# A change to a kernel

A Trainium2 kernel in raw Bass for eight cores. Each change is traced through the code before it is run; then its result is given, and at the end why.

## The inputs

From the reference program:

~~~python
D_MODEL = 2048
BATCH = 4
SEQ = 4096
DEPTH = 1
MIX_WIDTH = D_MODEL
POOL_WIDTH = MIX_WIDTH // 2
LRU_WIDTH = MIX_WIDTH - POOL_WIDTH
POOL_WINDOWS = (2, 4, 8, 16)
N_POOL_GROUPS = len(POOL_WINDOWS)
POOL_GROUP = POOL_WIDTH // N_POOL_GROUPS
LRU_HEADS = 8
LRU_HEAD_DIM = LRU_WIDTH // LRU_HEADS
CONV_WIDTH = 4
LRU_C = 8.0
N_MEM = 256
XATTN_HEADS = 4
XATTN_HEAD_DIM = D_MODEL // XATTN_HEADS
D_FF = 4 * D_MODEL
LN_EPS = 1e-5
DEEPNORM_ALPHA = (2.0 * DEPTH) ** 0.25
DEEPNORM_BETA = (8.0 * DEPTH) ** -0.25
def setup_inputs(seed: int = 0) -> dict:
    key = jax.random.key(seed)
    ks = jax.random.split(key, 32)
    f32 = jnp.float32
    def nrm(k, shape, scale):
        return jax.random.normal(k, shape, f32) * scale
    L = DEPTH
    u = jax.random.uniform(ks[10], (L, LRU_WIDTH), f32, 0.9, 0.999)
    s = u ** (1.0 / LRU_C)
    lam = jnp.log(s) - jnp.log1p(-s)
    return {
        "x": nrm(ks[0], (BATCH, SEQ, D_MODEL), 1.0),
        "mem": nrm(ks[1], (BATCH, N_MEM, D_MODEL), 1.0),
        "w_in": nrm(ks[2], (L, D_MODEL, POOL_WIDTH + 2 * LRU_WIDTH), D_MODEL ** -0.5),
        "conv_w": nrm(ks[3], (L, CONV_WIDTH, LRU_WIDTH), CONV_WIDTH ** -0.5),
        "conv_b": nrm(ks[4], (L, LRU_WIDTH), 0.01),
        "w_a": nrm(ks[5], (L, LRU_HEADS, LRU_HEAD_DIM, LRU_HEAD_DIM), LRU_HEAD_DIM ** -0.5),
        "b_a": nrm(ks[6], (L, LRU_HEADS, LRU_HEAD_DIM), 0.01),
        "w_x": nrm(ks[7], (L, LRU_HEADS, LRU_HEAD_DIM, LRU_HEAD_DIM), LRU_HEAD_DIM ** -0.5),
        "b_x": nrm(ks[8], (L, LRU_HEADS, LRU_HEAD_DIM), 0.01),
        "lru_lambda": lam,
        "w_pool": nrm(ks[11], (L, N_POOL_GROUPS, POOL_GROUP, POOL_GROUP), POOL_GROUP ** -0.5),
        "b_pool": nrm(ks[12], (L, N_POOL_GROUPS, POOL_GROUP), 0.01),
        "pool_scale": 1.0 + nrm(ks[13], (L, POOL_WIDTH), 0.1),
        "w_out": nrm(ks[14], (L, MIX_WIDTH, D_MODEL), MIX_WIDTH ** -0.5 * DEEPNORM_BETA),
        "ln1_g": 1.0 + nrm(ks[15], (L, D_MODEL), 0.05),
        "ln1_b": nrm(ks[16], (L, D_MODEL), 0.01),
        "w_q": nrm(ks[17], (L, D_MODEL, D_MODEL), D_MODEL ** -0.5),
        "w_k": nrm(ks[18], (L, D_MODEL, D_MODEL), D_MODEL ** -0.5),
        "w_v": nrm(ks[19], (L, D_MODEL, D_MODEL), D_MODEL ** -0.5 * DEEPNORM_BETA),
        "w_o": nrm(ks[20], (L, D_MODEL, D_MODEL), D_MODEL ** -0.5 * DEEPNORM_BETA),
        "ln2_g": 1.0 + nrm(ks[21], (L, D_MODEL), 0.05),
        "ln2_b": nrm(ks[22], (L, D_MODEL), 0.01),
        "w_ff1": nrm(ks[23], (L, D_MODEL, D_FF), D_MODEL ** -0.5 * DEEPNORM_BETA),
        "w_ff2": nrm(ks[24], (L, D_FF, D_MODEL), D_FF ** -0.5 * DEEPNORM_BETA),
        "ln3_g": 1.0 + nrm(ks[25], (L, D_MODEL), 0.05),
        "ln3_b": nrm(ks[26], (L, D_MODEL), 0.01),
    }
~~~

## The kernel

This version passes the check below. Parts that the changes do not touch are left out, as marked.

~~~python
import contextlib
import numpy as np
import concourse.bass as bass
import concourse.mybir as mybir
from concourse.bass_utils import run_bass_kernel_spmd
F32 = mybir.dt.float32
BF16 = mybir.dt.bfloat16
ALU = mybir.AluOpType
AF = mybir.ActivationFunctionType
D = 2048
SEQ = 4096
NB = 4
NCORE = 8
TOK = 2048
T = 1024
NPASS = 2
KC = 16
ALPHA = 2.0 ** 0.25
LN_EPS = 1e-5
NPP = 256
BW = 256
NSLOT = 6
NPRE = 16
C_CONVW, C_CONVB, C_BA, C_BX, C_LAM, C_BPOOL, C_PSCALE = 0, 32, 40, 48, 56, 64, 72
C_LN = 80
C_FLAG, C_OMF, C_RC = 176, 177, 178
P_CH, P_C, P_HBA, P_HBX, P_BPS, P_E, P_L = 0, 8, 16, 24, 32, 40, 48
P_SC = 512.0 ** -0.5
U_OFF, XC_OFF, THA_OFF, A_OFF, THI_OFF, UP_OFF, Q_OFF, R_OFF = 0, 3120, 6192, 8240, 10288, 12336, 14416, 15456
PORD = (3, 2, 1, 0)
JORD = (6, 7, 4, 5, 2, 3, 0, 1)
NSTG = 6
def head(p, i):
    if p:
        return i
    return i % 8 if i < 16 else JORD[i - 16]
def bigs(p, r):
    if not 0 <= r < 8:
        return []
    if p:
        return [("pool", r // 2, r % 2)]
    if r % 2 == 0:
        return [("gate", r, 0), ("gate", r + 1, 0)]
    return [("pool", r // 2, 0), ("pool", r // 2, 1)]
def plin_block(p, r):
    return {3: 0, 5: 1, 7: 2, 8: 3}.get(r) if p else {2: 0, 4: 1, 6: 2, 8: 3}.get(r)
def pd_u(p, i):
    return 0 if p or i < 16 else 3 * (3 * (i - 16) % 2)
def pd_big(p, r, h):
    return 3 if p else 3 * ((3 * r + 1 + h) % 2)
def pd_gx(p, i):
    return 2 if p or i >= 15 else 3
def kv_tasks(p, step):
    if p or not 2 <= step <= 22:
        return []
    return [step - 2] if step < 12 else [10 + 2 * (step - 12), 11 + 2 * (step - 12)]
def kv_units(t):
    h, i = divmod(t, 8)
    return 24 * h + (0, 2, 4, 8, 12, 14, 16, 20)[i]
def kv_groups(p, step):
    return [(t, u) for t in kv_tasks(p, step) for u in range(2 + 2 * (t % 4 // 2))]
def kv_store(t, u):
    h, i = divmod(t, 8)
    return 16 * h + (0, 0, 0, 4, 0, 0, 8, 12)[i] + u
# ... lines 65 to 67 left out
        for step in range(-2, 24 - 16 * p):
# ... lines 69 to 77 left out
def halves(li):
    if li == 0:
        return [(h, c) for c in range(4) for h in range(2)] + [(h, c) for h in range(2) for c in range(4, KC)]
    if li == 1:
        return [(h, c) for h in range(2) for c in range(KC)]
    return ([(0, c) for c in range(12)] + [(1, c) for c in range(4)] + [(0, c) for c in range(12, KC)]
            + [(1, c) for c in range(4, KC)])
HSEQ = [halves(li) for li in range(3)]
HLAST = [[max(n for n, (h2, c) in enumerate(HSEQ[li]) if h2 == h) for h in range(2)] for li in range(3)]
HFIRST = [[min(n for n, (h2, c) in enumerate(HSEQ[li]) if h2 == h) for h in range(2)] for li in range(3)]
def z_no(p, li, n):
    return 96 * p + 32 * li + n
def n_no(p, li, h, c):
    return 96 * p + 32 * li + 16 * h + c
def x_no(p, li, h, c):
    return 64 * p + 32 * li + 16 * h + c
def r_no(p, li, n):
    return 144 * p + (0, 32, 64)[li] + n
def f_no(p, r, n):
    return 76 * p + (0, 28, 44, 60)[r] + n
# ... lines 98 to 113 left out
    for step in range(-2, 24):
# ... lines 115 to 129 left out
        for li, name in ((0, "out"), (1, ""), (2, "f2")):
# ... lines 131 to 152 left out
    for first, last, name in sorted(uses):
# ... lines 154 to 159 left out
    def __init__(self, handle):
        self.h = handle
        self.n = 0
    def up(self, ins):
        ins.then_inc(self.h, 1)
        self.n += 1
        return self.n
def build_nc():
    nc = bass.Bass("TRN2", target_bir_lowering=False)
    def dram(name, shape, kind="ExternalInput"):
        return nc.dram_tensor(name, list(shape), F32, kind=kind).ap()
    xT = dram("xT", [D, TOK])
# ... lines 172 to 187 left out
    ms = nc.dram_tensor("ms", [4, 128, 4, 1024], BF16, kind="Internal").ap()
    ns = nc.dram_tensor("ns", [4, 128, 8, 512], BF16, kind="Internal").ap()
    outT = dram("outT", [D, TOK], kind="ExternalOutput")
    es = contextlib.ExitStack()
    with es:
        def sb(name, shape, dt):
            return es.enter_context(nc.sbuf_tensor(name, list(shape), dt))
        xf = sb("xf", [128, KC * T + 128], F32)
        xb = sb("xb", [128, KC, T], BF16)
# ... lines 197 to 204 left out
        ones = sb("ones", [128, 128], BF16)
# ... lines 206 to 209 left out
        G = [sb(f"G{i}", [128, T], F32) for i in range(4)]
        Bq = [sb(f"B{i}", [128, T], BF16) for i in range(2)]
        xhb = sb("xhb", [128, KC * 16], BF16)
        xhf = xhb.bitcast(F32)
        PD = [es.enter_context(nc.psum_tensor(f"pd{i}", [128, T], F32)) for i in range(4)]
        GB = [g.bitcast(BF16) for g in G]
        PB = [b.bitcast(BF16) for b in PD]
        xfB = xf.bitcast(BF16)
        PS = psum_buffers()
        SB = small_banks()
        RING = ring_plan()
        def sem(name):
            return es.enter_context(nc.semaphore(name))
        l_ring = [sem(f"l_ring{i}") for i in range(NSLOT)]
        l_pp, l_ws, l_mem, l_xh, l_x1 = (sem(n) for n in ("l_pp", "l_ws", "l_mem", "l_xh", "l_x1"))
        l_px = [[sem(f"l_px{i}_{q}") for q in range(4)] for i in range(3)]
# ... lines 226 to 231 left out
        m_out, m_stat, m_s, m_t, m_o, m_f1, m_f2 = (
            sem(n) for n in ("m_out", "m_stat", "m_s", "m_t", "m_o", "m_f1", "m_f2"))
        a_init, a_u, a_conv, a_bq, a_ta, a_ti, a_exp, a_exp2, a_mult = (
            sem(n) for n in ("a_init", "a_u", "a_conv", "a_bq", "a_ta", "a_ti", "a_exp", "a_exp2", "a_mult"))
        a_gate, a_halo, a_up, a_py, a_e, a_pt, a_relu = (
            sem(n) for n in ("a_gate", "a_halo", "a_up", "a_py", "a_e", "a_pt", "a_relu"))
        a_z2, a_std, a_x, a_xb, a_log = (sem(n) for n in ("a_z2", "a_std", "a_x", "a_xb", "a_log"))
        d_ones, d_par, d_uc, d_conv, d_cu, d_rst, d_y = (
            sem(n) for n in ("d_ones", "d_par", "d_uc", "d_conv", "d_cu", "d_rst", "d_y"))
        d_mix, d_cp, d_res, d_zb, d_var, d_norm, d_sq, d_kv, d_nb, d_p = (
            sem(n) for n in ("d_mix", "d_cp", "d_res", "d_zb", "d_var", "d_norm", "d_sq", "d_kv", "d_nb", "d_p"))
        d_step = Steps(sem("d_step"))
        def xfc(c):
            return xf[:, c * T:(c + 1) * T]
        def sv(off, i, width, lo, n):
            b = off + i * width
            return xf[:, b + lo:b + lo + n]
        def s_u(i, lo, n):
            return sv(U_OFF, i, 1040, lo, n)
        def s_up(i, lo, n):
            return sv(UP_OFF, i, 1040, lo, n)
        def s_xc(i):
            return sv(XC_OFF, i, 1024, 0, T)
        def s_tha(i, n=T):
            return sv(THA_OFF, i, 1024, 0, n)
        def s_a(i):
            return sv(A_OFF, i, 1024, 0, T)
        def s_thi(i):
            return sv(THI_OFF, i, 1024, 0, T)
        def s_qr(st, lo, n):
            return sv(Q_OFF if st % 2 == 0 else R_OFF, 0, 1040, lo, n)
        def memv(k):
            return GB[k // 8][:, (k % 8) * 256:(k % 8) * 256 + 256]
        def small(w, i, lo=0, n=4):
            return xhf[:, 32 * w + 4 * i + lo:32 * w + 4 * i + lo + n]
        def kvt(d, lo, n):
            return GB[2][:, d * 256 + lo:d * 256 + lo + n]
        def stg(n):
            i = n % NSTG
            return GB[2][:, 1024 + i * 512:1536 + i * 512] if i < 2 else GB[3][:, i * 512 - 1024:i * 512 - 512]
        def half(b, lo, n):
            return PD[1][:, 512 * b + lo:512 * b + lo + n]
        def bank(k):
            return PD[k // 2][:, (k % 2) * 512:(k % 2 + 1) * 512]
        def xfh(h, c):
            return xf[:, c * T + h * 512:c * T + h * 512 + 512]
        def xbh(h, c):
            return xb[:, c, h * 512:(h + 1) * 512]
        def gh(i, h):
            return G[i][:, h * 512:(h + 1) * 512]
        def zq(n):
            return Bq[n % 4 // 2][:, (n % 2) * 512:(n % 2 + 1) * 512]
        def zb(li, n):
            if li < 2:
                return xbh(*HSEQ[li][n])
            return GB[3][:, (n % 4) * 512:(n % 4 + 1) * 512]
        def col(t, c):
            return t[:, c:c + 1]
        def chain(p):
            return (24, 0, 16) if p == 0 else (8, 24, 0)
        def tensor_program(e):
            ps_free = {}
            def block(*name):
                s, n = RING[name]
                e.wait_ge(l_ring[s], 16 * n)
                return s
            def ready_bank(*banks):
                for k in banks:
                    if k in ps_free and (k == banks[0] or ps_free[k] != ps_free.get(banks[0])):
                        e.wait_ge(*ps_free[k])
            def ready(b):
                ready_bank(2 * b, 2 * b + 1)
            def release(b, sem, n):
                ps_free[2 * b] = ps_free[2 * b + 1] = (sem, n)
            def release_bank(k, sem, n):
                ps_free[k] = (sem, n)
            def take(key):
                b = PS[key]
                ready(b)
                return b
            def take_half(key):
                ready_bank(2 + SB[key])
                return SB[key]
            def proj_part(b, s, off, src, q):
                for k in range(4 * q, 4 * q + 4):
                    for tt in range(2):
                        ins = e.matmul(PD[b][:, tt * 512:(tt + 1) * 512], lhsT=ring[:, s, k * BW + off:k * BW + off + 128],
                                       rhs=src[:, k, tt * 512:(tt + 1) * 512], start=(k == 0), stop=(k == KC - 1))
                return ins
            def proj(b, s, off, src, done=None, n0=0, skip=0, between=None):
                for k in range(KC):
                    if done is not None:
                        e.wait_ge(done, n0 + skip + k + 1)
                    if between is not None:
                        between(k)
                    for tt in range(2):
                        ins = e.matmul(PD[b][:, tt * 512:(tt + 1) * 512], lhsT=ring[:, s, k * BW + off:k * BW + off + 128],
                                       rhs=src[:, k, tt * 512:(tt + 1) * 512], start=(k == 0), stop=(k == KC - 1))
                return ins
            def proj4(p, order, chunk):
# ... lines 332 to 346 left out
                for n in range(8):
                    release_bank(n, d_res, r_no(p, 0, n) + 1)
            def proj_half(k0, s, off, src, h, due=None, n0=0, between=None):
                ready_bank(k0)
                for k in range(KC):
                    if due is not None:
                        e.wait_ge(due, n0 + k + 1)
                    if between is not None:
                        between(k)
                    ins = e.matmul(bank(k0), lhsT=ring[:, s, k * BW + off:k * BW + off + 128],
                                   rhs=src[:, k, h * 512:(h + 1) * 512], start=(k == 0), stop=(k == KC - 1))
                return ins
            def stat(p, li, n):
                h, c = HSEQ[li][n]
                if n == HFIRST[li][h]:
                    ready_bank(4 + 2 * h, 5 + 2 * h)
                first, last = n == HFIRST[li][h], n == HLAST[li][h]
                e.wait_ge(d_zb, z_no(p, li, n) + 1)
                e.matmul(bank(4 + 2 * h), lhsT=ones[:], rhs=zb(li, n), start=first, stop=last)
                e.wait_ge(a_z2, z_no(p, li, n) + 1)
                e.matmul(bank(5 + 2 * h), lhsT=ones[:], rhs=zq(n), start=first, stop=last).then_inc(m_stat, 1)
                if last:
                    for k in (4 + 2 * h, 5 + 2 * h):
                        release_bank(k, d_var, 6 * p + 2 * li + h + 1)
            def kv_group(t, u):
                h, i = divmod(t, 8)
                s = block("kv", t)
# ... lines 374 to 381 left out
                elif i < 4:
                    e.wait_ge(d_kv, kv_units(8 * h) + 4)
                    for r in range(2):
                        for d in range(4):
# ... lines 386 to 388 left out
                else:
                    e.wait_ge(d_kv, kv_units(8 * h + 4) + 4)
                    for d in range(4):
                        o = d * 1024 + (u % 2) * 512
# ... lines 393 to 396 left out
            def halo(g, n):
                s = block("P", 0, n)
                b = take_half(("halo", n))
                if n == 0:
                    e.wait_ge(l_xh, 16)
                for h in range(2):
                    for k in range(KC):
                        o = k * BW + h * 128
                        ins = e.matmul(half(b, 16 * h, 16), lhsT=ring[:, s, o:o + 128], rhs=xhb[:, k * 16:(k + 1) * 16],
                                       start=(k == 0), stop=(k == KC - 1))
                ins.then_inc(m_halo, 1)
                release_bank(2 + b, a_halo, n + 1)
            def pool_linear(p, n, q):
                g = PORD[n]
                tt, h = divmod(q, 2)
                if p == 0 and n == 0 and q == 0:
                    e.wait_ge(l_ws, 48)
                e.wait_ge(d_mix, 8 * p + 2 * n + 2)
                b = take_half(("plin", p, n, q))
                for k in range(2):
                    ins = e.matmul(half(b, 0, 512), lhsT=wp[:, g, k, h * 128:(h + 1) * 128],
                                   rhs=tb[:, 2 * g + k, tt * 512:(tt + 1) * 512], start=(k == 0), stop=(k == 1))
                ins.then_inc(m_plin, 1)
                release_bank(2 + b, a_py, 16 * p + 4 * n + q + 1)
            def lru_gate(wt, b, i, j, done, freed):
                ready(b)
                for tt in range(2):
                    ins = e.matmul(PD[b][:, tt * 512:(tt + 1) * 512], lhsT=wt[:, j, :],
                                   rhs=Bq[i % 2][:, tt * 512:(tt + 1) * 512], start=True, stop=True)
                ins.then_inc(done, 1)
                release(b, freed, i + 1)
# ... lines 428 to 482 left out
                    if not groups:
                        for t, u in kv[4:]:
                            kv_group(t, u)
                        if lin is not None:
                            for q in range(4):
                                pool_linear(p, lin, q)
            def behind(p, li, n0, n1):
                due = list(range(n0, n1))
                def between(k):
                    if due and k % 4 == 3:
                        stat(p, li, due.pop(0))
                return between
            def out_groups(p, li, start, name, src, done, late):
                due = 0
                for n in range(start, 32):
                    h, c = HSEQ[li][n]
                    s = block(name, p, c // 2 + 24 * (li == 2))
                    if late is not None and n == 0:
                        ins = proj_half(n % 4, s, 0, src, h, *late)
                    else:
                        ins = proj_half(n % 4, s, (c % 2) * 128, src, h)
                    ins.then_inc(done, 1)
                    release_bank(n % 4, d_res, r_no(p, li, n + 48 * (li == 2)) + 1)
                    for _ in range(2):
                        if due <= n - 2:
                            stat(p, li, due)
                            due += 1
            def attention(p, h, behind_li, n0, n1):
                sm = [block("M", p, q) for q in range(4)]
                between = behind(p, behind_li, n0, n1)
                def turn(i):
                    k0 = 4 + 2 * h + i % 2
                    e.wait_ge(d_p, 8 * p + i + 1)
                    ready_bank(k0)
                    for c in range(8):
                        ins = e.transpose(out=PB[k0 // 2][:, (k0 % 2) * T + c * 128:(k0 % 2) * T + (c + 1) * 128],
                                          in_=tb[:, 8 + i % 4, c * 128:(c + 1) * 128], identity=idn[:])
                    ins.then_inc(m_t, 1)
                    release_bank(k0, a_pt, 8 * p + i + 1)
                for i in range(4 * h, 4 * h + 4):
                    b = i % 2
                    ready(b)
                    for k in range(KC):
                        if i % 4 == 0:
                            e.wait_ge(a_xb, x_no(p, 0, h, k) + 1)
                            between(k)
                        if i % 4 and k == 13:
                            turn(i - 1)
                        for hf in range(2):
                            o = (k % 4) * 1024 + hf * 512
                            ins = e.matmul(bank(2 * b + hf), lhsT=xb[:, k, i * 128:(i + 1) * 128],
                                           rhs=ring[:, sm[k // 4], o:o + 512], start=(k == 0), stop=(k == KC - 1))
                    ins.then_inc(m_s, 1)
                    release(b, a_e, 32 * p + 4 * i + 4)
                def weigh(s, c, lo, n):
                    for k in range(8):
                        o = k * 512 + (c % 4) * 128
                        ins = e.matmul(bank(c % 4)[:, lo:lo + n], lhsT=ring[:, s, o:o + 128],
                                       rhs=tb[:, k, h * 512 + lo:h * 512 + lo + n], start=(k == 0), stop=(k == 7))
                    return ins
                s = block("N", p, h, 0)
                e.wait_ge(a_pt, 8 * p + 4 * h + 3)
                for c in range(4):
                    ready_bank(c)
                    if c == 3:
                        turn(4 * h + 3)
                    weigh(s, c, 0, 384)
                e.wait_ge(a_pt, 8 * p + 4 * h + 4)
                due = 16 * h
                for c in range(KC):
                    if c < 4:
                        ins = weigh(s, c, 384, 128)
                    else:
                        if c % 4 == 0:
                            s = block("N", p, h, c // 4)
                        ready_bank(c % 4)
                        ins = weigh(s, c, 0, 512)
                    ins.then_inc(m_o, 1)
                    release_bank(c % 4, d_res, r_no(p, 1, 16 * h + c) + 1)
                    for _ in range(2):
                        if c >= 4 and due <= 16 * h + c - 3:
                            stat(p, 1, due)
                            due += 1
            for p in range(NPASS):
                if p:
                    between = behind(0, 2, 30, 32)
                    for j in range(8):
                        if j == 0:
                            e.wait_ge(l_x1, 64)
                        s = block("G", p, j // 2)
                        b = take(("gate", p, j))
                        proj(b, s, (j % 2) * 128, xb, between=between if j == 0 else None).then_inc(m_gate, 1)
                        release(b, a_gate, 8 * p + j + 1)
                lru(p)
                def mixed(k):
                    if k < 8:
                        e.wait_ge(a_py, 16 * p + 4 * (3 - k // 2) + 4)
                    else:
                        e.wait_ge(d_y, NPRE + 8 * p + (JORD.index(k - 8) if p == 0 else k - 8) + 1)
                ys = [8 + head(p, i) for i in range(24 - 16 * p - 8, 24 - 16 * p)]
                proj4(p, [6, 7, 4, 5, 2, 3] + ys[:6] + [0, 1] + ys[6:], mixed)
                out_groups(p, 0, 8, "out", tb, m_out, None)
                if p == 0:
                    e.wait_ge(l_id, 16)
                attention(p, 0, 0, 30, 32)
                attention(p, 1, 1, 13, 16)
                between = behind(p, 1, 29, 32)
                for n in range(24):
                    h, j = divmod(n, 12)
                    s = block("f1", p, j // 2)
                    ins = proj_half(n % 4, s, (j % 2) * 128, xb, h, a_xb if j == 0 else None, x_no(p, 1, h, 0),
                                    between if n == 0 else None)
                    ins.then_inc(m_f1, 1)
                    release_bank(n % 4, a_relu, f_no(p, 0, n) + 1)
                for r in range(4):
                    for j in range(0 if r else 12, KC):
                        n = f_no(p, r, j if r else j + 12)
                        s = block("f1", p, 8 * r + j // 2)
                        b = take(("f1", p, r, j))
                        proj(b, s, (j % 2) * 128, xb).then_inc(m_f1, 1)
                        release(b, a_relu, n + 1)
                    if r == 3:
# ... lines 605 to 609 left out
                            ins = proj(b, s, (c % 2) * 128, tb)
                        else:
                            ins = proj(b, s, 0, tb, d_sq, f_no(p, r, 0), 12 if r == 0 else 0)
                        ins.then_inc(m_f2, 1)
                        release(b, d_res, r_no(p, 2, 16 * r + c) + 1)
                out_groups(p, 2, 0, "f2", tb, m_f2, (d_sq, f_no(p, 3, 0)))
            for n in range(30, 32):
                stat(1, 2, n)
        def scalar_program(e):
            def pool_out(p, n, q):
                g = PORD[n]
                tt, h = divmod(q, 2)
                oc = 2 * g + h
                e.wait_ge(m_plin, 16 * p + 4 * n + 2 * tt + 2)
                e.activation(out=tb[:, oc, tt * 512:(tt + 1) * 512], in_=half(SB["plin", p, n, q], 0, 512),
                             func=AF.Identity, bias=col(dp, P_BPS + oc), scale=col(pp, C_PSCALE + oc)).then_inc(a_py, 1)
            def big_out(p, r, h):
                groups = bigs(p, r)
# ... lines 628 to 631 left out
                if kind == "gate":
                    e.wait_ge(m_gate, 8 * p + a + 1)
                    e.activation(out=tb[:, 8 + JORD[a], :], in_=src, func=AF.Gelu_apprx_tanh).then_inc(a_gate, 1)
                else:
                    e.wait_ge(m_pool, 8 * p + 2 * a + c + 1)
                    if a:
                        e.wait_ge(d_mix, 8 * p + 2 * (a - 1) + c + 1)
                    e.activation(out=s_up(c, 16, T), in_=src, func=AF.Copy).then_inc(a_up, 1)
            def lru(p):
                n, base, off = chain(p)
                for step in range(-2, n):
# ... lines 643 to 688 left out
                    if 0 <= step + 1 < n:
                        i, k = base + step + 1, (step + 1) % 3
                        e.wait_ge(d_conv, i + 1)
                        if i >= 2:
                            e.wait_ge(m_gx, i - 1)
                        e.activation(out=Bq[i % 2][:], in_=s_xc(k), func=AF.Copy).then_inc(a_bq, 1)
                    if lin is not None and not early:
                        for q in range(4):
                            pool_out(p, lin, q)
                    big_out(p, ahead, 1)
                    if step + 2 < n:
                        i, k = base + step + 2, (step + 2) % 3
                        e.wait_ge(m_u, i + 1)
                        if i >= 3:
                            e.wait_ge(d_cu, i - 2)
                        if p == 1 and step == -2:
                            e.wait_ge(st_out, 32 * KC)
                        e.activation(out=s_u(k, 16, T), in_=PD[pd_u(p, step + 2)][:, :], func=AF.Copy).then_inc(a_u, 1)
            def square(p, li, n):
                h, c = HSEQ[li][n]
                e.wait_ge(d_res, r_no(p, li, n + 48 * (li == 2)) + 1)
                if n >= 4 or li:
                    e.wait_ge(m_stat, z_no(p, li, n) - 3 if n >= 4 else z_no(p, li, 0))
                else:
                    e.wait_ge(m_gx, NPRE + 8 * p + 8)
                e.activation(out=zq(n), in_=xfh(h, c), func=AF.Square).then_inc(a_z2, 1)
            def deviation(p, li, h):
                i = 6 * p + 2 * li + h + 1
                e.wait_ge(d_var, i)
                e.activation(out=gh(1, h), in_=gh(1, h), func=AF.Ln, bias=LN_EPS).then_inc(a_log, 1)
                e.wait_ge(a_log, i)
                e.activation(out=gh(1, h), in_=gh(1, h), func=AF.Exp, scale=-0.5).then_inc(a_std, 1)
            def scale(p, li, h, c0, c1):
                cg = C_LN + 32 * li
                for c in range(c0, c1):
                    e.wait_ge(d_norm, n_no(p, li, h, c) + 1)
                    e.activation(out=xfh(h, c), in_=gh(2, c % 2), func=AF.Identity, bias=col(pp, cg + 16 + c),
                                 scale=col(pp, cg + c)).then_inc(a_x, 1)
                    if li < 2:
                        e.activation(out=xbh(h, c), in_=gh(2, c % 2), func=AF.Identity, bias=col(pp, cg + 16 + c),
                                     scale=col(pp, cg + c)).then_inc(a_xb, 1)
            def squares(p, li):
                for n in range(32):
                    square(p, li, n)
                    if n == HLAST[li][0] + 2:
                        deviation(p, li, 0)
                    elif n > HLAST[li][0] + 2 and n <= HLAST[li][0] + 10:
                        c = 2 * (n - HLAST[li][0] - 3)
                        scale(p, li, 0, c, c + 2)
            def attention(p, h, li, lh):
                def expo(i):
                    e.wait_ge(d_nb, 8 * p + i + 1)
                    if i >= 4:
                        e.wait_ge(m_t, 8 * p + i - 3)
                    for hd in range(4):
                        ins = e.activation(out=tb[:, 8 + i % 4, hd * 256:(hd + 1) * 256],
                                           in_=PD[i % 2][:, hd * 256:(hd + 1) * 256], func=AF.Exp, scale=P_SC,
                                           bias=small(1, i, hd, 1), accum_out=small(2, i, hd, 1))
                        ins.then_inc(a_e, 1)
                def turned(i):
                    k0 = 4 + 2 * h + i % 2
                    e.wait_ge(m_t, 8 * p + i + 1)
                    e.activation(out=tb[:, 0:8, i * 128:(i + 1) * 128],
                                 in_=PB[k0 // 2][:, (k0 % 2) * T:(k0 % 2 + 1) * T].rearrange("p (c t) -> p c t", t=128),
                                 func=AF.Copy).then_inc(a_pt, 1)
                i0 = 4 * h
                deviation(p, li, lh)
                scale(p, li, lh, 0, 2)
                for i in range(3):
                    expo(i0 + i)
                    scale(p, li, lh, 3 * i + 2, 3 * i + 4)
                    turned(i0 + i)
                    scale(p, li, lh, 3 * i + 4, 3 * i + 5)
                expo(i0 + 3)
                scale(p, li, lh, 11, 12)
                turned(i0 + 3)
                for c in range(KC):
                    square(p, 1, 16 * h + c)
                    if c < 4:
                        scale(p, li, lh, 12 + c, 13 + c)
            def relu(n, b, out):
                e.wait_ge(m_f1, n + 1)
                if n % 76 >= 2:
                    e.wait_ge(d_sq, n - 1)
                e.activation(out=out, in_=b, func=AF.Relu).then_inc(a_relu, 1)
# ... lines 774 to 803 left out
        def vector_program(e):
            def after(n):
                e.wait_ge(d_step.h, n)
# ... lines 807 to 939 left out
            def residual(x, done, m, src, a, w):
                e.wait_ge(done, m)
                if w is not None:
                    e.wait_ge(*w)
                if a:
                    ins = e.scalar_tensor_tensor(out=x, in0=x, scalar=ALPHA, in1=src, op0=ALU.mult, op1=ALU.add)
                else:
                    ins = e.tensor_tensor(out=x, in0=x, in1=src, op=ALU.add)
                ins.then_inc(d_res, 1)
            def cast(p, li, n):
                h, c = HSEQ[li][n]
                e.wait_ge(d_res, r_no(p, li, n + 48 * (li == 2)) + 1)
                if li == 2 and n >= 4:
                    e.wait_ge(m_stat, z_no(p, li, n) - 3)
                e.tensor_copy(out=zb(li, n), in_=xfh(h, c)).then_inc(d_zb, 1)
            def moments(p, li, h):
                if p == 0 and li == 0 and h == 0:
                    for i in range(NSTG):
                        e.wait_ge(st_kv[i], 16 * len(range(i, 64, NSTG)))
                e.wait_ge(m_stat, z_no(p, li, HLAST[li][h]) + 1)
                after(d_step.up(e.tensor_scalar(out=gh(0, h), in0=bank(4 + 2 * h), scalar1=1.0 / D, scalar2=None,
                                                op0=ALU.mult)))
                after(d_step.up(e.tensor_tensor(out=gh(1, h), in0=gh(0, h), in1=gh(0, h), op=ALU.mult)))
                e.scalar_tensor_tensor(out=gh(1, h), in0=bank(5 + 2 * h), scalar=1.0 / D, in1=gh(1, h),
                                       op0=ALU.mult, op1=ALU.subtract).then_inc(d_var, 1)
            def shift(p, li, h):
                e.wait_ge(a_std, 6 * p + 2 * li + h + 1)
                after(d_step.up(e.scalar_tensor_tensor(out=gh(0, h), in0=gh(0, h), scalar=-1.0, in1=gh(1, h),
                                                       op0=ALU.mult, op1=ALU.mult)))
            def normal(p, li, h, c0, c1):
                for c in range(c0, c1):
                    t = gh(2, c % 2)
                    if li < 2 and x_no(0, li, h, c) >= 2:
                        e.wait_ge(a_xb, x_no(p, li, h, c) - 1)
                    elif li < 2 and p:
                        e.wait_ge(a_x, 96 * p)
                    elif li == 2 and 16 * h + c >= 2:
                        e.wait_ge(a_x, n_no(p, li, h, c) - 1)
                    elif li == 2:
                        e.wait_ge(a_xb, 64 * (p + 1))
                    after(d_step.up(e.tensor_tensor(out=t, in0=xfh(h, c), in1=gh(1, h), op=ALU.mult)))
                    e.tensor_tensor(out=t, in0=t, in1=gh(0, h), op=ALU.add).then_inc(d_norm, 1)
            def residuals(p, li):
                for n in range(32):
                    h, c = HSEQ[li][n]
                    if li == 0:
                        src = bank(n if n < 8 else n % 4)
                        residual(xfh(h, c), m_out, 32 * p + n + 1, src, True, (l_xf[c], 16 * (p + 1)))
                    else:
                        residual(xfh(h, c), m_f2, 80 * p + 48 + n + 1, bank(n % 4), False, None)
                    cast(p, li, n)
                    if n == HLAST[li][0] + 2:
                        moments(p, li, 0)
                    elif n > HLAST[li][0] + 2 and n <= HLAST[li][0] + 10:
                        c = 2 * (n - HLAST[li][0] - 3)
                        if c == 0:
                            shift(p, li, 0)
                        normal(p, li, 0, c, c + 2)
            def attention(p, h, li, lh):
                def maxima(i):
                    e.wait_ge(m_s, 8 * p + i + 1)
                    after(d_step.up(e.tensor_reduce(out=small(0, i), in_=PD[i % 2][:, :].rearrange("p (h m) -> p h m", m=256),
                                                    axis=mybir.AxisListType.X, op=ALU.max, negate=True)))
                    e.tensor_scalar(out=small(1, i), in0=small(0, i), scalar1=P_SC, scalar2=None,
                                    op0=ALU.mult).then_inc(d_nb, 1)
                def normalise(i):
                    e.wait_ge(a_e, 32 * p + 4 * i + 4)
                    after(d_step.up(e.reciprocal(out=small(3, i), in_=small(2, i))))
                    for hd in range(4):
                        pt = tb[:, 8 + i % 4, hd * 256:(hd + 1) * 256]
                        ins = e.tensor_scalar(out=pt, in0=pt, scalar1=small(3, i, hd, 1), scalar2=None, op0=ALU.mult)
                    ins.then_inc(d_p, 1)
                i0 = 4 * h
                moments(p, li, lh)
                shift(p, li, lh)
                normal(p, li, lh, 0, 2)
                for i in range(4):
                    maxima(i0 + i)
                    normal(p, li, lh, 3 * i + 2, 3 * i + 3)
                    normalise(i0 + i)
                    if i < 3:
                        normal(p, li, lh, 3 * i + 3, 3 * i + 5)
                for c in range(KC):
                    n = 16 * h + c
                    residual(xfh(h, c), m_o, 32 * p + n + 1, bank(c % 4), True, (a_x, n_no(p, 0, h, c) + 1))
                    cast(p, 1, n)
                    if c < 4:
                        normal(p, li, lh, 12 + c, 13 + c)
            def squared(n, out, src):
                e.wait_ge(a_relu, n + 1)
                e.tensor_tensor(out=out, in0=src, in1=src, op=ALU.mult).then_inc(d_sq, 1)
            e.memset(ones[:], 1.0).then_inc(d_ones, 1)
            e.memset(car_h[:], 0.0).then_inc(d_ones, 1)
            e.memset(car_u[:], 0.0).then_inc(d_ones, 1)
            e.wait_ge(a_init, 2)
# ... lines 1035 to 1072 left out
        def gpsimd_program(e):
            used = {}
            def load(name, src, done, n):
                s = RING[name][0]
                if s in used:
                    e.wait_ge(*used[s])
                e.dma_start(out=ring[:, s], in_=src).then_inc(l_ring[s], 16)
                used[s] = (done, n)
            def load_part(dst, src, t0, q, done):
                e.dma_start(out=dst[:, 4 * q:4 * q + 4, :], in_=src[512 * q:512 * q + 512, t0:t0 + T].rearrange(
                    "(k p) t -> p k t", p=128)).then_inc(done, 16)
            def load_kv(t):
                h, i = divmod(t, 8)
                load(("kv", t), (w_k, w_q, w_v, w_o)[i // 2][2 * h + i % 2], m_kv, kv_units(t + 1))
            load_part(xb, xpT, 0, 0, l_px[0][0])
            for step in range(-2, 23):
# ... lines 1089 to 1115 left out
                    load_part(tb, xpT, T, step - 3, l_px[1][step - 3])
                if step == 7:
                    e.dma_start(out=wp[:], in_=w_pool.rearrange("g (k p) n -> p g k n", p=128)).then_inc(l_ws, 16)
                    e.dma_start(out=idn[:], in_=ident[:, :]).then_inc(l_id, 16)
                    e.dma_start(out=xhb[:, :].rearrange("p (k t) -> p k t", t=16),
                                in_=xhT.rearrange("(k p) t -> p k t", p=128)).then_inc(l_xh, 16)
                if 8 <= step < 12:
                    if step == 8:
                        e.wait_ge(m_u, 8)
                    load_part(xb, xT, 0, step - 8, l_px[2][step - 8])
            for p in range(NPASS):
                if p:
                    for b in range(4):
                        load(("G", p, b), w_in[8 + b], m_gate, 8 * p + 2 * b + 2)
                    for b in range(4):
                        load(("L", p, b), w_in[4 + b], m_u, 24 + 2 * b + 2)
# ... lines 1132 to 1153 left out
        def sync_program(e):
            def store_kv(t, u):
                h, i = divmod(t, 8)
                n = kv_store(t, u)
                e.wait_ge(d_kv, kv_units(t) + u + 1)
                if i < 4:
                    k = 2 * u % 4
                    dst = ms[2 * (t % 2) + u // 2, :, k:k + 2, h * 256:(h + 1) * 256]
                    src = stg(n).rearrange("p (k m) -> p k m", m=256)
                else:
                    dst = ns[2 * (t % 2) + u % 2, :, 2 * h + u // 2, :]
                    src = stg(n)
                e.dma_start(out=dst, in_=src).then_inc(st_kv[n % NSTG], 16)
# ... lines 1167 to 1185 left out
            def _(e):
                tensor_program(e)
            @block.scalar
            def _(e):
                scalar_program(e)
            @block.vector
            def _(e):
                vector_program(e)
            @block.gpsimd
            def _(e):
                gpsimd_program(e)
            @block.sync
            def _(e):
                sync_program(e)
    return nc
def _prep_inputs(inputs):
# ... lines 1202 to 1204 left out
    def blocks(w):
        K, N = w.shape
        b = w.reshape(K // D, KC, 128, N // BW, BW).transpose(0, 3, 2, 1, 4)
        return np.ascontiguousarray(b).reshape(K // D * (N // BW), 128, KC * BW)
    def fold(w):
        return np.ascontiguousarray(w.reshape(4, 4, 128, 2, 1024).transpose(0, 3, 2, 1, 4)).reshape(8, 128, KC * BW)
# ... lines 1211 to 1216 left out
    def cols(v, n):
        return np.asarray(v, np.float32).reshape(n, 128).T
# ... lines 1219 to 1229 left out
    for core in range(NCORE):
# ... lines 1231 to 1246 left out
_NC_CACHE = {}
def kernel(**inputs):
    in_maps = _prep_inputs(inputs)
    if "nc" not in _NC_CACHE:
        _NC_CACHE["nc"] = build_nc()
    nc = _NC_CACHE["nc"]
    res = run_bass_kernel_spmd(nc, in_maps, core_ids=list(range(NCORE)))
    out = np.empty((NB, SEQ, D), np.float32)
    for core in range(NCORE):
        b, half = core // 2, core % 2
        out[b, half * TOK:(half + 1) * TOK, :] = res.results[core]["outT"].T
    return out
~~~

## The check

Each version is built for the chip and then run in the instruction-level simulator with its race detector on. The run must end, and the outputs must be finite and agree with the reference within bounds. A version can fail by a data race, a semaphore race, a deadlock, NaN or inf, wrong values, a read of memory that it has not written, or a refusal by the build. The simulator fills memory that was never written with NaN and refuses most reads of bytes that still belong to an earlier tile. The race detector takes semaphore waits and drains, with what follows from them, as order. Queue order serves between TensorE's matmuls and transposes, except in the row-tile case below; on another engine it does not order a compute instruction's write after an earlier compute instruction's read, whatever the distance. It also counts as data races, when nothing orders them, two engines on one PSUM bank and 32-partition quadrant, reads included; two matmuls from different row tiles of one tiling mode into one bank and quadrant; and two Pool instructions in which different Q7 cores both read or both write the same 16 partitions, the cores being counted from each operand's start partition. A wait on an engine's compute instruction covers its earlier compute instructions. Most reads of SBUF or PSUM bytes last written under another tensor's name are refused, padding included.

## Change 1, to the kernel above

~~~diff
--- before.py
+++ after.py
@@ -84,9 +84,12 @@
             + [(1, c) for c in range(4, KC)])
 HSEQ = [halves(li) for li in range(3)]
 HLAST = [[max(n for n, (h2, c) in enumerate(HSEQ[li]) if h2 == h) for h in range(2)] for li in range(3)]
-HFIRST = [[min(n for n, (h2, c) in enumerate(HSEQ[li]) if h2 == h) for h in range(2)] for li in range(3)]
-def z_no(p, li, n):
-    return 96 * p + 32 * li + n
+PAIRS = [[(h, c // 2, n) for n, (h, c) in enumerate(HSEQ[li]) if c % 2] for li in range(3)]
+PLAST = [[max(m for m, (h2, q, n) in enumerate(PAIRS[li]) if h2 == h) for h in range(2)] for li in range(3)]
+PFIRST = [[min(m for m, (h2, q, n) in enumerate(PAIRS[li]) if h2 == h) for h in range(2)] for li in range(3)]
+PAIR_AT = [{n: m for m, (h, q, n) in enumerate(PAIRS[li])} for li in range(3)]
+def z_no(p, li, m):
+    return 48 * p + 16 * li + m
 def n_no(p, li, h, c):
     return 96 * p + 32 * li + 16 * h + c
 def x_no(p, li, h, c):
@@ -238,8 +241,8 @@
         a_z2, a_std, a_x, a_xb, a_log = (sem(n) for n in ("a_z2", "a_std", "a_x", "a_xb", "a_log"))
         d_ones, d_par, d_uc, d_conv, d_cu, d_rst, d_y = (
             sem(n) for n in ("d_ones", "d_par", "d_uc", "d_conv", "d_cu", "d_rst", "d_y"))
-        d_mix, d_cp, d_res, d_zb, d_var, d_norm, d_sq, d_kv, d_nb, d_p = (
-            sem(n) for n in ("d_mix", "d_cp", "d_res", "d_zb", "d_var", "d_norm", "d_sq", "d_kv", "d_nb", "d_p"))
+        d_mix, d_cp, d_res, d_zb, d_zz, d_var, d_norm, d_sq, d_kv, d_nb, d_p = (
+            sem(n) for n in ("d_mix", "d_cp", "d_res", "d_zb", "d_zz", "d_var", "d_norm", "d_sq", "d_kv", "d_nb", "d_p"))
         d_step = Steps(sem("d_step"))
         def xfc(c):
             return xf[:, c * T:(c + 1) * T]
@@ -279,12 +282,15 @@
             return xb[:, c, h * 512:(h + 1) * 512]
         def gh(i, h):
             return G[i][:, h * 512:(h + 1) * 512]
-        def zq(n):
-            return Bq[n % 4 // 2][:, (n % 2) * 512:(n % 2 + 1) * 512]
-        def zb(li, n):
+        def pair(li, m):
+            h, q, n = PAIRS[li][m]
+            return xf[:, 2 * q * T:2 * q * T + 2 * T].rearrange("p (k t) -> p k t", t=T)[:, :, h * 512:(h + 1) * 512]
+        def zp(li, m, w):
+            h, q, n = PAIRS[li][m]
             if li < 2:
-                return xbh(*HSEQ[li][n])
-            return GB[3][:, (n % 4) * 512:(n % 4 + 1) * 512]
+                return xbh(h, 2 * q + w)
+            i = 2 * w + m % 2
+            return GB[3][:, i * 512:(i + 1) * 512]
         def col(t, c):
             return t[:, c:c + 1]
         def chain(p):
@@ -356,15 +362,15 @@
                     ins = e.matmul(bank(k0), lhsT=ring[:, s, k * BW + off:k * BW + off + 128],
                                    rhs=src[:, k, h * 512:(h + 1) * 512], start=(k == 0), stop=(k == KC - 1))
                 return ins
-            def stat(p, li, n):
-                h, c = HSEQ[li][n]
-                if n == HFIRST[li][h]:
+            def stat(p, li, m):
+                h = PAIRS[li][m][0]
+                first, last = m == PFIRST[li][h], m == PLAST[li][h]
+                if first:
                     ready_bank(4 + 2 * h, 5 + 2 * h)
-                first, last = n == HFIRST[li][h], n == HLAST[li][h]
-                e.wait_ge(d_zb, z_no(p, li, n) + 1)
-                e.matmul(bank(4 + 2 * h), lhsT=ones[:], rhs=zb(li, n), start=first, stop=last)
-                e.wait_ge(a_z2, z_no(p, li, n) + 1)
-                e.matmul(bank(5 + 2 * h), lhsT=ones[:], rhs=zq(n), start=first, stop=last).then_inc(m_stat, 1)
+                e.wait_ge(d_zb, z_no(p, li, m) + 1)
+                e.matmul(bank(4 + 2 * h), lhsT=ones[:], rhs=zp(li, m, 0), start=first, stop=last)
+                e.wait_ge(d_zz, z_no(p, li, m) + 1)
+                e.matmul(bank(5 + 2 * h), lhsT=ones[:], rhs=zp(li, m, 1), start=first, stop=last).then_inc(m_stat, 1)
                 if last:
                     for k in (4 + 2 * h, 5 + 2 * h):
                         release_bank(k, d_var, 6 * p + 2 * li + h + 1)
@@ -486,8 +492,8 @@
                         if lin is not None:
                             for q in range(4):
                                 pool_linear(p, lin, q)
-            def behind(p, li, n0, n1):
-                due = list(range(n0, n1))
+            def behind(p, li, m0, m1):
+                due = list(range(m0, m1))
                 def between(k):
                     if due and k % 4 == 3:
                         stat(p, li, due.pop(0))
@@ -503,13 +509,12 @@
                         ins = proj_half(n % 4, s, (c % 2) * 128, src, h)
                     ins.then_inc(done, 1)
                     release_bank(n % 4, d_res, r_no(p, li, n + 48 * (li == 2)) + 1)
-                    for _ in range(2):
-                        if due <= n - 2:
-                            stat(p, li, due)
-                            due += 1
-            def attention(p, h, behind_li, n0, n1):
+                    if due < 16 and PAIRS[li][due][2] <= n - 2:
+                        stat(p, li, due)
+                        due += 1
+            def attention(p, h, behind_li, m0, m1):
                 sm = [block("M", p, q) for q in range(4)]
-                between = behind(p, behind_li, n0, n1)
+                between = behind(p, behind_li, m0, m1)
                 def turn(i):
                     k0 = 4 + 2 * h + i % 2
                     e.wait_ge(d_p, 8 * p + i + 1)
@@ -548,7 +553,7 @@
                         turn(4 * h + 3)
                     weigh(s, c, 0, 384)
                 e.wait_ge(a_pt, 8 * p + 4 * h + 4)
-                due = 16 * h
+                due = 8 * h
                 for c in range(KC):
                     if c < 4:
                         ins = weigh(s, c, 384, 128)
@@ -559,13 +564,12 @@
                         ins = weigh(s, c, 0, 512)
                     ins.then_inc(m_o, 1)
                     release_bank(c % 4, d_res, r_no(p, 1, 16 * h + c) + 1)
-                    for _ in range(2):
-                        if c >= 4 and due <= 16 * h + c - 3:
-                            stat(p, 1, due)
-                            due += 1
+                    if c >= 4 and PAIRS[1][due][2] <= 16 * h + c - 3:
+                        stat(p, 1, due)
+                        due += 1
             for p in range(NPASS):
                 if p:
-                    between = behind(0, 2, 30, 32)
+                    between = behind(0, 2, 15, 16)
                     for j in range(8):
                         if j == 0:
                             e.wait_ge(l_x1, 64)
@@ -584,9 +588,9 @@
                 out_groups(p, 0, 8, "out", tb, m_out, None)
                 if p == 0:
                     e.wait_ge(l_id, 16)
-                attention(p, 0, 0, 30, 32)
-                attention(p, 1, 1, 13, 16)
-                between = behind(p, 1, 29, 32)
+                attention(p, 0, 0, 15, 16)
+                attention(p, 1, 1, 6, 8)
+                between = behind(p, 1, 14, 16)
                 for n in range(24):
                     h, j = divmod(n, 12)
                     s = block("f1", p, j // 2)
@@ -613,8 +617,7 @@
                         ins.then_inc(m_f2, 1)
                         release(b, d_res, r_no(p, 2, 16 * r + c) + 1)
                 out_groups(p, 2, 0, "f2", tb, m_f2, (d_sq, f_no(p, 3, 0)))
-            for n in range(30, 32):
-                stat(1, 2, n)
+            stat(1, 2, 15)
         def scalar_program(e):
             def pool_out(p, n, q):
                 g = PORD[n]
@@ -705,13 +708,16 @@
                             e.wait_ge(st_out, 32 * KC)
                         e.activation(out=s_u(k, 16, T), in_=PD[pd_u(p, step + 2)][:, :], func=AF.Copy).then_inc(a_u, 1)
             def square(p, li, n):
-                h, c = HSEQ[li][n]
+                m = PAIR_AT[li].get(n)
+                if m is None:
+                    return
                 e.wait_ge(d_res, r_no(p, li, n + 48 * (li == 2)) + 1)
-                if n >= 4 or li:
-                    e.wait_ge(m_stat, z_no(p, li, n) - 3 if n >= 4 else z_no(p, li, 0))
-                else:
+                if z_no(p, li, m) >= 2:
+                    e.wait_ge(d_zz, z_no(p, li, m) - 1)
+                if li == 0 and m < 2:
                     e.wait_ge(m_gx, NPRE + 8 * p + 8)
-                e.activation(out=zq(n), in_=xfh(h, c), func=AF.Square).then_inc(a_z2, 1)
+                e.activation(out=Bq[m % 2][:, :].rearrange("p (k t) -> p k t", t=512), in_=pair(li, m),
+                             func=AF.Square).then_inc(a_z2, 1)
             def deviation(p, li, h):
                 i = 6 * p + 2 * li + h + 1
                 e.wait_ge(d_var, i)
@@ -946,17 +952,26 @@
                 else:
                     ins = e.tensor_tensor(out=x, in0=x, in1=src, op=ALU.add)
                 ins.then_inc(d_res, 1)
-            def cast(p, li, n):
-                h, c = HSEQ[li][n]
-                e.wait_ge(d_res, r_no(p, li, n + 48 * (li == 2)) + 1)
-                if li == 2 and n >= 4:
-                    e.wait_ge(m_stat, z_no(p, li, n) - 3)
-                e.tensor_copy(out=zb(li, n), in_=xfh(h, c)).then_inc(d_zb, 1)
+            def sums(p, li, n):
+                m = PAIR_AT[li].get(n)
+                if m is not None:
+                    e.wait_ge(d_res, r_no(p, li, n + 48 * (li == 2)) + 1)
+                    if li == 2 and m >= 2:
+                        e.wait_ge(m_stat, z_no(p, li, m) - 1)
+                    h, c = HSEQ[li][n]
+                    e.tensor_tensor(out=zp(li, m, 0), in0=xfh(h, c - 1), in1=xfh(h, c), op=ALU.add).then_inc(d_zb, 1)
+                m = PAIR_AT[li].get(n - 1)
+                if m is not None:
+                    e.wait_ge(a_z2, z_no(p, li, m) + 1)
+                    if li == 2 and m >= 2:
+                        e.wait_ge(m_stat, z_no(p, li, m) - 1)
+                    e.tensor_tensor(out=zp(li, m, 1), in0=Bq[m % 2][:, 0:512], in1=Bq[m % 2][:, 512:1024],
+                                    op=ALU.add).then_inc(d_zz, 1)
             def moments(p, li, h):
                 if p == 0 and li == 0 and h == 0:
                     for i in range(NSTG):
                         e.wait_ge(st_kv[i], 16 * len(range(i, 64, NSTG)))
-                e.wait_ge(m_stat, z_no(p, li, HLAST[li][h]) + 1)
+                e.wait_ge(m_stat, z_no(p, li, PLAST[li][h]) + 1)
                 after(d_step.up(e.tensor_scalar(out=gh(0, h), in0=bank(4 + 2 * h), scalar1=1.0 / D, scalar2=None,
                                                 op0=ALU.mult)))
                 after(d_step.up(e.tensor_tensor(out=gh(1, h), in0=gh(0, h), in1=gh(0, h), op=ALU.mult)))
@@ -987,7 +1002,9 @@
                         residual(xfh(h, c), m_out, 32 * p + n + 1, src, True, (l_xf[c], 16 * (p + 1)))
                     else:
                         residual(xfh(h, c), m_f2, 80 * p + 48 + n + 1, bank(n % 4), False, None)
-                    cast(p, li, n)
+                    sums(p, li, n)
+                    if n == 31:
+                        sums(p, li, 32)
                     if n == HLAST[li][0] + 2:
                         moments(p, li, 0)
                     elif n > HLAST[li][0] + 2 and n <= HLAST[li][0] + 10:
@@ -1022,9 +1039,10 @@
                 for c in range(KC):
                     n = 16 * h + c
                     residual(xfh(h, c), m_o, 32 * p + n + 1, bank(c % 4), True, (a_x, n_no(p, 0, h, c) + 1))
-                    cast(p, 1, n)
+                    sums(p, 1, n)
                     if c < 4:
                         normal(p, li, lh, 12 + c, 13 + c)
+                sums(p, 1, 16 * h + 16)
             def squared(n, out, src):
                 e.wait_ge(a_relu, n + 1)
                 e.tensor_tensor(out=out, in0=src, in1=src, op=ALU.mult).then_inc(d_sq, 1)
@@ -1119,10 +1137,10 @@
                     e.dma_start(out=idn[:], in_=ident[:, :]).then_inc(l_id, 16)
                     e.dma_start(out=xhb[:, :].rearrange("p (k t) -> p k t", t=16),
                                 in_=xhT.rearrange("(k p) t -> p k t", p=128)).then_inc(l_xh, 16)
-                if 8 <= step < 12:
-                    if step == 8:
+                if 10 <= step < 14:
+                    if step == 10:
                         e.wait_ge(m_u, 8)
-                    load_part(xb, xT, 0, step - 8, l_px[2][step - 8])
+                    load_part(xb, xT, 0, step - 10, l_px[2][step - 10])
             for p in range(NPASS):
                 if p:
                     for b in range(4):
~~~

### Trace

1. The hunks in order.
   - `HFIRST` goes. `PAIRS`, `PLAST`, `PFIRST` and `PAIR_AT` arrive; `z_no` becomes 48p + 16li + m.
   - Semaphore `d_zz` is added.
   - `zq`/`zb` become `pair` (a strided xf view) and `zp` (xb for li<2, four GB[3] slots for li=2).
   - `stat` takes a pair index and waits `d_zb`, then `d_zz`.
   - `behind`, `out_groups` and the PE `attention` issue stats per pair.
   - ACT `square` runs per pair into `Bq[m % 2]`.
   - DVE `cast` becomes `sums`: add x pairs (`d_zb`), add squares (`d_zz`).
   - `moments` uses `PLAST`; `residuals` adds `sums(p, li, 32)`; DVE `attention` adds a call after its c loop.
   - The xb reload moves from Pool steps 8–11 to 10–13.

2. Tables.
   - li=0 gives pair ends n = 2,3,6,7,9,11,…,19 (m 0–9), then 21,…,31 (m 10–15). PLAST is 9 and 15.
   - li=1 and li=2 have every odd n, so m = n//2. For li=1, PLAST is 7 and 15; for li=2 it is 9 and 15.
   - Each li has 16 pairs, matching `z_no`.

3. Operands. `pair` is [128,2,512] fp32 at 2q·T, q at most 7, inside xf. The Square output is Bq viewed [128,2,512], matching. The adds are DVE tensor_tensor on SBUF with both inputs starting at partition 0, so the Trainium skill's vector page on inputs in different quadrants raises nothing. The bf16 outputs feed ordinary matmuls. Each legal.

4. Does Bq reuse hold? Square m waits `d_zz >= z_no - 1`, the count through m-2, whose add read the same Bq. For li=0 and m<2, `m_gx, NPRE + 8 * p + 8` covers the gate readers. In pass 1, ACT waits `st_out, 32 * KC` before `a_u`, and the later `a_bq` write follows it. That wait depends on the stored outputs, hence on the last stats. Closed, if `d_zz` counts are true.

5. GB[3] slots at li=2: slots 0,1 hold x sums and 2,3 hold squares. Pair m waits `m_stat >= z_no - 1`, the stat of m-2. For m<2 the first `m_f2` wait follows all 16 `d_sq` waits of the late group, so the f1 users are past. Closed.

6. li=0 by hand on PE: n=8 stat 0, n=9 stat 1, n=10 stat 2, n=11 stat 3, n=12 stat 4, n=13 stat 5, n=15 stat 6, n=21 stat 9, n=31 stat 14. `behind` does 15. On DVE, `sums(20)` emits the square add of m=9, and `moments` at n=21 waits for stat 9, which PE issues after group 21. ACT does `square(21)` before `deviation`. DVE at n=31 runs `sums(31)` and then `sums(32)`, which finds get(31)=15. Sixteen `d_zz` increments, no cycle.

7. xf hazards: the ACT Square read precedes ACT `scale` writes through `a_z2`, `d_zz`, `m_stat` and `d_norm`. DVE reads in `sums` reach `scale` the same way. Both closed.

8. li=1 by hand on DVE, h=0.
   - c=1 emits x sum 0; c=2 emits square add 0; …; c=15 emits x sum 7.
   - After the loop, `sums(p, 1, 16 * h + 16)` is `sums(p,1,16)`: get(16) is None and get(15) is 7, so it emits square add 7. In pass 0, `d_zz` is then 16 + 8 = 24.

9. li=1, h=1. Is boundary n=16 visited again? Yes: c=0 gives n=16 and the loop calls `sums(p, 1, n)`. get(16) is None and get(15) is again 7. A second square add of pair 7 is emitted: it reads Bq[1], writes `zp(1,7,1)` = xbh(0,15), and increments `d_zz` to 25.

10. Is the repeated write harmful itself? Stat 7 was read before `moments(p,1,0)` through `m_stat`. ACT's later `scale` of chunk 15 waits a `d_norm` that DVE issues at c=3, after the stray add, and overwrites it. ACT's Square m=9 into Bq[1] waits `d_res` of n=19, issued after the stray. The bytes come to no harm.

11. Is the count harmful? `stat(0,1,8)` waits `d_zz >= z_no + 1` = 16 + 8 + 1 = 25. The stray add already reaches 25. The real square add 8 is emitted in `sums(18)`, at c=2, and makes it 26.

12. Does another wait order stat 8 after square add 8? PE issues stat 8 after c=4, since 17 <= 16 + 4 - 3.
   - Before it, c=4's `ready_bank(0)` waits `d_res` of n=16.
   - `d_zb >= 25` is met by the x sum in `sums(17)`.
   - Square add 8 comes after the residual of n=18, whose `d_res` PE awaits only at c=6.
   - `a_z2` is no longer awaited by PE.

   Nothing on PE orders its read of `zp(1,8,1)` = xbh(1,1) after DVE's write. It is an unordered read after write, and early reading would take the earlier normalised activations there.

13. Later effect: every following stat accepts one `d_zz` increment too few, and pass 1 adds another. Extra increments only loosen waits, so no hang comes from them. All increments are DVE's, in queue order, so the semaphore itself is not raced.

14. PE li=1 indices: c=4,6,…,14 issue six stats, leaving 6,7 and 14,15 for `behind(…, 6, 8)` and `behind(…, 14, 16)`. Banks 4–7 keep their release order. Closed.

15. The xb reload at Pool steps 10–13 keeps `e.wait_ge(m_u, 8)` before it, so the first eight projections have finished reading. The ring loads between and the consumer steps are in lines left out of lru, ring_plan and gpsimd_program. The tb parts at steps 3–6 for i=8 suggest room before i=16, but this is not proved.

16. Precision: pair sums and squares round to bf16 before 2048-wide fp32 averaging; no sizeable error is expected.

17. Forecast: the duplicated `sums(p, 1, 16)` advances `d_zz` by one, so the stat of pair 8 in li=1, pass 0, reads xbh(1,1) with no order after the DVE add that writes it. That is a missing order on every schedule, which the race detector should report. Wrong statistics are the secondary possibility, and the unseen Pool order is a lesser doubt.

Verdict before the run: it fails with a data race (chance of passing: 4 in 100).

### Result

The version failed with a data race.

~~~text
RaceCondition: Single-core race (core 0)
WRITE(xb) without proper synchronization with prior op READ(xb) which is PE instruction #3546, but this WRITE is only synchronized with PE instructions through #3528.
Prior Instruction I-4303 :  PE Matmult out=[dt.float32@pd3_set+512:[[1024, 128], [1, 512]]] in=[dt.bfloat16@xb_set+1536:[[16384, 128], [1, 512]], dt.bfloat16@ones_set:[[128, 128], [1, 128]]] start_tensor_calc=True stop_tensor_calc=False tile_size=(128, 128) tile_position=(0, 0)  update:S[m_stat]++1
Current Instruction I-19638 : DVE TensorTensor out=[dt.bfloat16@xb_set+1536:[[16384, 128], [1, 512]]] in=[dt.bfloat16@B0_set:[[1024, 128], [1, 512]], dt.bfloat16@B0_set+512:[[1024, 128], [1, 512]]] op=AluOpType.add  update:S[d_zz]++1
~~~

## Trying a fix

Steps 9 to 12 found it. `xb_set+1536` is xbh(1,1), `B0_set` is the square add of pair 8, and PE #3546, on `pd3_set+512`, is its stat, past #3528. The repair must emit pair 7's add once, before `moments(p, 1, 0)`, so the c = 0 call goes.

~~~diff
--- before.py
+++ after.py
@@ -1040,5 +1040,6 @@
                     n = 16 * h + c
                     residual(xfh(h, c), m_o, 32 * p + n + 1, bank(c % 4), True, (a_x, n_no(p, 0, h, c) + 1))
-                    sums(p, 1, n)
+                    if c:
+                        sums(p, 1, n)
                     if c < 4:
                         normal(p, li, lh, 12 + c, 13 + c)
~~~

At c = 0 the index n is even, so no x sum is lost, and the call after the loop still supplies pairs 7 and 15. `d_zz` then gains 16 per layer, and each stat waits for its own square add. Dropping the call after the loop instead would deadlock `moments`. The remaining risks are a hidden order in pass 1 or the li=2 slots, and bf16 rounding of the pair sums; both look small. Chance of passing: 87 in 100.

The patched version passed the check.

The run confirms that one square add per pair closes the reported race, and it shows no second one; the patched version was not run on a chip. The patch cures the fault and gives up nothing of the change: only the repeated add at h=1, c=0 goes, since at h=0 the skipped call emitted nothing. A guard inside `sums` for `li == 1` and n=16 would serve only if it spared the call after the loop.

## Why change 1 failed

A `wait_ge` on a counting semaphore orders a consumer after its producer only if the increments that can arrive without that producer stay below the count waited for. Here `stat` waits for `z_no(p, li, m) + 1`, which counts one `d_zz` increment per pair, and the repeated add of pair 7 supplied the increment meant for pair 8. In the run the read by `stat` came first, so the report names the later write as the one without synchronisation. Before the change, `cast` and `square` each ran once per n, and PE waited on `d_zb` and `a_z2` with matching counts. A chip would be exposed too: the Trainium skill's architecture page calls unsynchronised engine access a real hazard, and PE could sum stale activations as squares (not run).

The trace in hindsight. The forecast was right. Steps 9, 11 and 12 decided it, and they hold: the repeated add of pair 7, the total 25, and no PE wait before stat 8 that covers square add 8.

Step 4 left its closing conditional on true `d_zz` counts. They were false from the repeated add in li=1 on, yet `d_res` still orders Bq: Square 10 waits for n=21, after square add 8.

Step 15 rested on left-out lines, and step 5 on `GB[3]` users in left-out code. The patched version keeps both the reload and these slots and passed, so the checker raises nothing there; that settles nothing about a chip. Step 16's precision is likewise within bounds in that run. No second fault showed.

To carry over. When a helper that lags one item behind is called both in a loop and once after it, run the boundary between two successive loops: one item emitted twice advances a counting semaphore once too often and can let a later consumer through before its producer, unless another wait orders the two.
